# Layer 0 feed-forward norm on the vector engine: normalisation and high/low split of `h` rewritten as one pipelined loop

A Trainium2 kernel in raw Bass, reviewed for correctness before it was run.

## The reference

~~~python
import math
import jax, jax.numpy as jnp
from jax import lax
import numpy as np
D_MODEL = 1024
BATCH = 1
SEQ = 256
DEPTH = 2
DEC_BATCH = 8
DEC_SEQ = 4
PAST_LEN = 2048
PAGE_SIZE = 128
MIX_A = D_MODEL // 2
SSM_GROUP = 16
NG_A = MIX_A // SSM_GROUP
SSM_STATE = 64
MIX_B = D_MODEL - MIX_A
HD_B = 64
NH_B = MIX_B // HD_B
CHUNK = 128
MIX_WIDTH = MIX_A + MIX_B
IN_WIDTH = MIX_A + 2 * MIX_B
D_FF = ((8 * D_MODEL // 3 + 63) // 64) * 64
N_EXPERTS = 8
TOP_K = 2
D_FF_EXPERT = D_FF // 2
N_DENSE = (DEPTH + 1) // 2
N_MOE = DEPTH // 2
EPS = 1e-6
DT_MIN = 1e-3
DT_MAX = 1e-1
kernel_name = "hybrid_s5_gmlp_decoder_step"
def rmsnorm(x, g):
    xf = x.astype(jnp.float32)
    y = xf * lax.rsqrt(jnp.mean(xf * xf, axis=-1, keepdims=True) + EPS)
    return (y * g.astype(jnp.float32)).astype(x.dtype)
def layernorm(x, g, b):
    xf = x.astype(jnp.float32)
    mu = jnp.mean(xf, axis=-1, keepdims=True)
    xc = xf - mu
    var = jnp.mean(xc * xc, axis=-1, keepdims=True)
    y = xc * lax.rsqrt(var + EPS) * g.astype(jnp.float32) + b.astype(jnp.float32)
    return y.astype(x.dtype)
def _cmul(ar, ai, br, bi):
    return ar * br - ai * bi, ar * bi + ai * br
def _scan_combine(e1, e2):
    a1r, a1i, b1r, b1i = e1
    a2r, a2i, b2r, b2i = e2
    ar, ai = _cmul(a2r, a2i, a1r, a1i)
    br, bi = _cmul(a2r, a2i, b1r, b1i)
    return ar, ai, br + b2r, bi + b2i
def s5_mixer(u, h0_re, h0_im, a_re, a_im, log_dt, b_re, b_im, c_re, c_im, d_skip, w_glu, b_glu):
    bsz, L = u.shape[0], u.shape[1]
    uf = u.astype(jnp.float32)
    dt = jnp.exp(log_dt.astype(jnp.float32))[:, None]
    lam_re = a_re.astype(jnp.float32)
    lam_im = a_im.astype(jnp.float32)
    mag = jnp.exp(lam_re * dt)
    ab_re = mag * jnp.cos(lam_im * dt)
    ab_im = mag * jnp.sin(lam_im * dt)
    den = lam_re * lam_re + lam_im * lam_im
    nr = ab_re - 1.0
    q_re = (nr * lam_re + ab_im * lam_im) / den
    q_im = (ab_im * lam_re - nr * lam_im) / den
    bb_re, bb_im = _cmul(q_re[..., None], q_im[..., None],
                         b_re.astype(jnp.float32), b_im.astype(jnp.float32))
    bu_re = jnp.einsum('blgh,gph->blgp', uf, bb_re)
    bu_im = jnp.einsum('blgh,gph->blgp', uf, bb_im)
    i_re, i_im = _cmul(ab_re, ab_im, h0_re.astype(jnp.float32), h0_im.astype(jnp.float32))
    bu_re = bu_re.at[:, 0].add(i_re)
    bu_im = bu_im.at[:, 0].add(i_im)
    lam_b_re = jnp.broadcast_to(ab_re, bu_re.shape)
    lam_b_im = jnp.broadcast_to(ab_im, bu_im.shape)
    _, _, h_re, h_im = lax.associative_scan(_scan_combine, (lam_b_re, lam_b_im, bu_re, bu_im), axis=1)
    y = (jnp.einsum('blgp,ghp->blgh', h_re, c_re.astype(jnp.float32))
         - jnp.einsum('blgp,ghp->blgh', h_im, c_im.astype(jnp.float32))
         + d_skip.astype(jnp.float32) * uf)
    y = jax.nn.gelu(y)
    z = jnp.einsum('blgh,ghk->blgk', y, w_glu.astype(jnp.float32)) + b_glu.astype(jnp.float32)
    out = z[..., :SSM_GROUP] * jax.nn.sigmoid(z[..., SSM_GROUP:])
    return out.reshape(bsz, L, MIX_A).astype(u.dtype), h_re[:, -1], h_im[:, -1]
def sgu_mixer(u, v, w_s, b_s, ln_g, ln_b):
    bsz, L = u.shape[0], u.shape[1]
    u = jax.nn.gelu(u)
    v = layernorm(jax.nn.gelu(v), ln_g, ln_b)
    c = min(L, CHUNK)
    n = L // c
    mask = jnp.tril(jnp.ones((c, c), dtype=bool))
    ws = jnp.where(mask[None], w_s[:, :c, :c], 0.0)
    vc = v.reshape(bsz, n, c, NH_B, HD_B)
    s = jnp.einsum('hqk,bnkhd->bnqhd', ws, vc) + b_s[:, :c].T[None, None, :, :, None]
    out = u * s.reshape(bsz, L, NH_B, HD_B)
    return out.reshape(bsz, L, MIX_B), v
def swiglu(x, wg, wu, wd):
    return (jax.nn.silu(x @ wg) * (x @ wu)) @ wd
def moe_swiglu(x, w_router, b_router, we_gate, we_up, we_down):
    logits = (x @ w_router).astype(jnp.float32) + b_router.astype(jnp.float32)
    top_v, top_i = lax.top_k(logits, TOP_K)
    top_w = jax.nn.softmax(top_v, axis=-1)
    gates = jnp.sum(jax.nn.one_hot(top_i, N_EXPERTS, dtype=jnp.float32) * top_w[..., None], axis=-2)
    out = jnp.zeros(x.shape, jnp.float32)
    for e in range(N_EXPERTS):
        out = out + gates[..., e:e + 1] * swiglu(x, we_gate[e], we_up[e], we_down[e]).astype(jnp.float32)
    return out.astype(x.dtype)
def _trunk(x, h0_re, h0_im, norm_mix, w_in, ssm_a_re, ssm_a_im, ssm_log_dt, ssm_b_re, ssm_b_im,
           ssm_c_re, ssm_c_im, ssm_d, glu_w, glu_b, sgu_w, sgu_b, sgu_ln_g, sgu_ln_b,
           out_norm_a, out_norm_b, w_out, norm_ffn, ffn_w_gate, ffn_w_up, ffn_w_down,
           router_w, router_b, moe_w_gate, moe_w_up, moe_w_down, norm_final):
    bsz, L = x.shape[0], x.shape[1]
    new_re, new_im, new_v = [], [], []
    for layer in range(DEPTH):
        hn = rmsnorm(x, norm_mix[layer])
        z = hn @ w_in[layer]
        ua = z[..., :MIX_A].reshape(bsz, L, NG_A, SSM_GROUP)
        ub = z[..., MIX_A:MIX_A + MIX_B].reshape(bsz, L, NH_B, HD_B)
        vb = z[..., MIX_A + MIX_B:].reshape(bsz, L, NH_B, HD_B)
        ya, hr, hi = s5_mixer(ua, h0_re[layer], h0_im[layer], ssm_a_re[layer], ssm_a_im[layer],
                              ssm_log_dt[layer], ssm_b_re[layer], ssm_b_im[layer],
                              ssm_c_re[layer], ssm_c_im[layer], ssm_d[layer],
                              glu_w[layer], glu_b[layer])
        yb, vn = sgu_mixer(ub, vb, sgu_w[layer], sgu_b[layer], sgu_ln_g[layer], sgu_ln_b[layer])
        ycat = jnp.concatenate([rmsnorm(ya, out_norm_a[layer]), rmsnorm(yb, out_norm_b[layer])], axis=-1)
        x = x + ycat @ w_out[layer]
        hn2 = rmsnorm(x, norm_ffn[layer])
        if layer % 2 == 0:
            j = layer // 2
            f = swiglu(hn2, ffn_w_gate[j], ffn_w_up[j], ffn_w_down[j])
        else:
            j = layer // 2
            f = moe_swiglu(hn2, router_w[j], router_b[j], moe_w_gate[j], moe_w_up[j], moe_w_down[j])
        x = x + f
        new_re.append(hr)
        new_im.append(hi)
        new_v.append(vn)
    y = rmsnorm(x, norm_final)
    return y, jnp.stack(new_re), jnp.stack(new_im), jnp.stack(new_v)
def setup_inputs(seed: int = 0) -> dict:
    key = jax.random.key(seed)
    ks = jax.random.split(key, 40)
    f32 = jnp.float32
    nrm = lambda k, shape, s: (jax.random.normal(k, shape, f32) * s)
    n_idx = jnp.arange(SSM_STATE, dtype=f32)
    inp = {}
    inp['x_prompt'] = nrm(ks[0], (BATCH, SEQ, D_MODEL), 1.0)
    inp['x_sample'] = nrm(ks[1], (DEC_BATCH, DEC_SEQ, D_MODEL), 1.0)
    inp['state_ssm_re'] = nrm(ks[2], (DEPTH, DEC_BATCH, NG_A, SSM_STATE), 0.5)
    inp['state_ssm_im'] = nrm(ks[3], (DEPTH, DEC_BATCH, NG_A, SSM_STATE), 0.5)
    inp['norm_mix'] = 1.0 + nrm(ks[4], (DEPTH, D_MODEL), 0.02)
    inp['w_in'] = nrm(ks[5], (DEPTH, D_MODEL, IN_WIDTH), D_MODEL ** -0.5)
    inp['ssm_a_re'] = -0.5 + nrm(ks[6], (DEPTH, NG_A, SSM_STATE), 0.01)
    inp['ssm_a_im'] = math.pi * n_idx + nrm(ks[7], (DEPTH, NG_A, SSM_STATE), 0.01)
    inp['ssm_log_dt'] = jax.random.uniform(ks[8], (DEPTH, NG_A), f32, math.log(DT_MIN), math.log(DT_MAX))
    inp['ssm_b_re'] = nrm(ks[9], (DEPTH, NG_A, SSM_STATE, SSM_GROUP), (2 * SSM_GROUP) ** -0.5)
    inp['ssm_b_im'] = nrm(ks[10], (DEPTH, NG_A, SSM_STATE, SSM_GROUP), (2 * SSM_GROUP) ** -0.5)
    inp['ssm_c_re'] = nrm(ks[11], (DEPTH, NG_A, SSM_GROUP, SSM_STATE), (2 * SSM_STATE) ** -0.5)
    inp['ssm_c_im'] = nrm(ks[12], (DEPTH, NG_A, SSM_GROUP, SSM_STATE), (2 * SSM_STATE) ** -0.5)
    inp['ssm_d'] = nrm(ks[13], (DEPTH, NG_A, SSM_GROUP), 1.0)
    inp['glu_w'] = nrm(ks[14], (DEPTH, NG_A, SSM_GROUP, 2 * SSM_GROUP), SSM_GROUP ** -0.5)
    inp['glu_b'] = nrm(ks[15], (DEPTH, NG_A, 2 * SSM_GROUP), 0.02)
    inp['sgu_w'] = nrm(ks[16], (DEPTH, NH_B, CHUNK, CHUNK), CHUNK ** -0.5)
    inp['sgu_b'] = 1.0 + nrm(ks[17], (DEPTH, NH_B, CHUNK), 0.02)
    inp['sgu_ln_g'] = 1.0 + nrm(ks[18], (DEPTH, NH_B, HD_B), 0.02)
    inp['sgu_ln_b'] = nrm(ks[19], (DEPTH, NH_B, HD_B), 0.02)
    inp['out_norm_a'] = 1.0 + nrm(ks[20], (DEPTH, MIX_A), 0.02)
    inp['out_norm_b'] = 1.0 + nrm(ks[21], (DEPTH, MIX_B), 0.02)
    inp['w_out'] = nrm(ks[22], (DEPTH, MIX_WIDTH, D_MODEL), MIX_WIDTH ** -0.5)
    inp['norm_ffn'] = 1.0 + nrm(ks[23], (DEPTH, D_MODEL), 0.02)
    inp['ffn_w_gate'] = nrm(ks[24], (N_DENSE, D_MODEL, D_FF), D_MODEL ** -0.5)
    inp['ffn_w_up'] = nrm(ks[25], (N_DENSE, D_MODEL, D_FF), D_MODEL ** -0.5)
    inp['ffn_w_down'] = nrm(ks[26], (N_DENSE, D_FF, D_MODEL), D_FF ** -0.5)
    inp['router_w'] = nrm(ks[27], (N_MOE, D_MODEL, N_EXPERTS), D_MODEL ** -0.5)
    inp['router_b'] = nrm(ks[28], (N_MOE, N_EXPERTS), 0.01)
    inp['moe_w_gate'] = nrm(ks[29], (N_MOE, N_EXPERTS, D_MODEL, D_FF_EXPERT), D_MODEL ** -0.5)
    inp['moe_w_up'] = nrm(ks[30], (N_MOE, N_EXPERTS, D_MODEL, D_FF_EXPERT), D_MODEL ** -0.5)
    inp['moe_w_down'] = nrm(ks[31], (N_MOE, N_EXPERTS, D_FF_EXPERT, D_MODEL), D_FF_EXPERT ** -0.5)
    inp['norm_final'] = 1.0 + nrm(ks[32], (D_MODEL,), 0.02)
    return inp
def reference(x_prompt, x_sample, state_ssm_re, state_ssm_im, norm_mix, w_in, ssm_a_re, ssm_a_im,
              ssm_log_dt, ssm_b_re, ssm_b_im, ssm_c_re, ssm_c_im, ssm_d, glu_w, glu_b, sgu_w, sgu_b,
              sgu_ln_g, sgu_ln_b, out_norm_a, out_norm_b, w_out, norm_ffn, ffn_w_gate, ffn_w_up,
              ffn_w_down, router_w, router_b, moe_w_gate, moe_w_up, moe_w_down, norm_final):
    weights = (norm_mix, w_in, ssm_a_re, ssm_a_im, ssm_log_dt, ssm_b_re, ssm_b_im, ssm_c_re, ssm_c_im,
               ssm_d, glu_w, glu_b, sgu_w, sgu_b, sgu_ln_g, sgu_ln_b, out_norm_a, out_norm_b, w_out,
               norm_ffn, ffn_w_gate, ffn_w_up, ffn_w_down, router_w, router_b, moe_w_gate, moe_w_up,
               moe_w_down, norm_final)
    h0 = jnp.zeros((DEPTH, x_prompt.shape[0], NG_A, SSM_STATE), jnp.float32)
    y_prompt, ssm_re_prompt, ssm_im_prompt, _ = _trunk(x_prompt, h0, h0, *weights)
    y_sample, ssm_re_sample, ssm_im_sample, sgu_v_sample = _trunk(x_sample, state_ssm_re, state_ssm_im, *weights)
    return (y_prompt, y_sample, ssm_re_prompt, ssm_im_prompt, ssm_re_sample, ssm_im_sample, sgu_v_sample)
_drawn_inputs = setup_inputs
def setup_inputs(seed=0):
    import zlib
    import numpy as np
    out = dict(_drawn_inputs(seed))
    spreads = {}
    factors = {'ssm_a_re': 63.54,
     'sgu_ln_g': 8.311,
     'sgu_ln_b': 8.06,
     'router_b': 4.583,
     'norm_final': 20.478,
     'sgu_b': 2.677}
    for name, (base, spread) in spreads.items():
        noise = np.random.default_rng([zlib.crc32(name.encode()), seed]).standard_normal(out[name].shape)
        drawn = base * np.exp(spread * noise) if base else spread * noise
        out[name] = __import__('jax').numpy.asarray(drawn.astype(out[name].dtype))
    for name, factor in factors.items():
        out[name] = (out[name] * factor).astype(out[name].dtype)
    return out
~~~

## The kernel before

This version passed the check below.

Parts that the change does not touch are left out, as marked.

~~~python
from contextlib import ExitStack
import numpy as np
import concourse.bass as bass
from concourse import mybir
F32 = mybir.dt.float32
F32R = mybir.dt.float32r
I32 = mybir.dt.int32
U32 = mybir.dt.uint32
ALU = mybir.AluOpType
ACT = mybir.ActivationFunctionType
AX = mybir.AxisListType
P = 128
DEPTH = 2
DM = 1024
KT = DM // P
BS, LS = 8, 4
NSAMP = BS * LS
NPROMPT = 256
T = NSAMP + NPROMPT
CH = 4
NCS = NSAMP // CH
NCP = NPROMPT // CH
NCH = NCS + NCP
TILES = [(0, NSAMP), (NSAMP, P), (NSAMP + P, P)]
MIX = DM // 2
MT = MIX // P
IN_W = 3 * MIX
NG, GH, NST = 32, 16, 64
NP = NG // 2
NH, HD = 8, 64
QC = 128
FF = 1376
FT = 11
NE = 8
EPS = 1e-6
PIECES = 4
FCH = [(0, 512), (512, 1024), (1024, FF)]
MAXPASS = 3
TAB = MAXPASS * NE + 1
TWO_PI = 6.283185307179586
C1 = 6.28125
C2 = TWO_PI - C1
ROUND = 12582912.0
PI_SAFE = 3.1415925
COLS = {}
_at = 0
for _name, _n in [("norm_mix", 8), ("out_norm_a", 4), ("out_norm_b", 4), ("norm_ffn", 8),
                  ("glu_b1", 4), ("glu_b2", 4), ("ssm_d", 4), ("a_re", 16), ("a_im", 16),
                  ("log_dt", 16)]:
    COLS[_name] = (_at, _n)
    _at += _n
NCOL = _at
X_OUT = [0, 24]
X_DENSE = [8, 16]
X_MOE = 32
NRAW, NSPLIT = 6, 9
HALF_CHUNKS = 33
DENSE = 2 * HALF_CHUNKS
EXP_CHUNKS = 2 * KT + FT
PAIR = 2 * EXP_CHUNKS
AHEAD = 6
SHIFT = 6
assert (DENSE + SHIFT) % NSPLIT == 0 and EXP_CHUNKS % NSPLIT == 0 and DENSE % NRAW == 0 and PAIR % NRAW == 0
POOL_SLOTS = (3, 7)
MPAIRS = 5
# ... lines 66 to 69 left out
PAIR_LOWS = {p: lows_before(DENSE + PAIR, p) - lows_before(DENSE, p) for p in (False, True)}
# ... lines 71 to 74 left out
def build(nc, x_d, consts_d, cols_d, misc_d, w_in_d, w_out_d, b_d, c_d, glu_d, ln_d, wst_d, wss_d,
# ... lines 76 to 78 left out
    with ctx:
        def sb(name, n, dt=F32):
            return ctx.enter_context(nc.sbuf_tensor(name, [P, n], dt))
        def sem(name):
            return ctx.enter_context(nc.semaphore(name))
        def over(*tensors):
            with ExitStack() as inner:
                return [inner.enter_context(nc.sbuf_tensor(name, [P, n], dt)) for name, n, dt in tensors]
        raw, split_g = over(("raw", NRAW * FF, F32), ("split_g", 2 * FF, F32R))
        G = sb("G", KT * IN_W)
        split_u, = over(("split_u", 8 * FF, F32R))
        U = sb("U", KT * FF)
        split_d, = over(("split_d", 8 * FF, F32R))
        D = sb("D", FT * DM)
        Md, = over(("Md", 2 * FT * T + KT * T, F32R))
        Me, = over(("Me", 9632, F32R))
        M = sb("M", 11584)
# ... lines 96 to 100 left out
        misc = sb("misc", 72)
        rs = sb("rs", 2 * T)
        sg = sb("sg", 2 * T)
        fin = sb("fin", 2 * NP * NCS)
# ... lines 105 to 119 left out
        wssv = M[0:NSAMP, 11328:11584].rearrange("p (h t) -> p h t", h=NH)
        def col(l, name, i=0, n=1):
            return cols[:, l * NCOL + COLS[name][0] + i:l * NCOL + COLS[name][0] + i + n]
        w_in = G[:, :].rearrange("p (k f) -> p k f", f=IN_W)
        w_out = D[:, 0:KT * DM].rearrange("p (k f) -> p k f", f=DM)
        BT = U[:, 0:4096].rearrange("p (r n s) -> p r n s", r=2, n=NP)
        CPX = U[:, 4096:9216].rearrange("p (r n s f) -> p r n s f", r=2, n=NP, s=CH + 1)
# ... lines 127 to 134 left out
        BPX = D[:, 0:4096].rearrange("p (r n s f) -> p r n s f", r=2, s=CH, n=NP)
# ... lines 136 to 152 left out
        S = M[:, 4096:6432].rearrange("p (r n c) -> p r n c", r=2, n=NP)
# ... lines 154 to 158 left out
        hid_l = Md[:, FT * T:2 * FT * T].rearrange("p (m t) -> p m t", t=T)
        h_h = Md[:, 2 * FT * T:].rearrange("p (k t) -> p k t", t=T)
        h_l = hbr[:, :].rearrange("p (k t) -> p k t", t=T)
        tok_h = Me[:, 0:3072].rearrange("p (t f) -> p t f", t=3)
        tok_l = Me[:, 3072:6144].rearrange("p (t f) -> p t f", t=3)
# ... lines 164 to 208 left out
        ps = ctx.enter_context(nc.psum_tensor("ps", [P, 8, 512], F32))
# ... lines 210 to 226 left out
        ms_mm = sem("ms_mm")
        sd_ready = sem("sd_ready")
        h_ready = sem("h_ready")
        xadd = sem("xadd")
        dt_ready = sem("dt_ready")
# ... lines 232 to 264 left out
        wo_mm = sem("wo_mm")
        hh_ready = sem("hh_ready")
        hl_ready = sem("hl_ready")
        gu_mm = sem("gu_mm")
        silu_ready = sem("silu_ready")
# ... lines 270 to 317 left out
        def _(sp):
# ... lines 319 to 381 left out
            for k in range(KT):
                if k < NRAW:
                    sp.wait_ge(raw_in[k], last_loads)
                sp.wait_ge(h_ready, 48 + k + 1)
                sp.dma_start(y_d[:, k, :], h[:, k, :]).then_inc(out_done, 16)
            sp.wait_ge(out_done, 16 * KT)
        @block.gpsimd
        def _(pool):
# ... lines 390 to 394 left out
            def low(n, i=None):
# ... lines 396 to 398 left out
                pool.tensor_tensor(lo[0:r, 0:w], raw_slot(n)[0:r, 0:w], hi[0:r, 0:w].bitcast(F32),
                                   ALU.subtract).then_inc(lo_pool, 1)
            for l in range(DEPTH):
                if l:
# ... lines 403 to 420 left out
                while n < NCP:
# ... lines 422 to 428 left out
                    link(pool.tensor_tensor(hi_i, bc(er, n), lo_i, ALU.mult))
                    pool.tensor_tensor(hi_r, hi_r, t1, ALU.subtract)
                    last = pool.tensor_tensor(hi_i, hi_i, t2, ALU.add)
                    n *= 2
# ... lines 433 to 438 left out
                    link(pool.tensor_tensor(sv(16), er, ei, ALU.mult))
                    pool.tensor_tensor(er, sv(14), sv(15), ALU.subtract)
                    link(pool.tensor_tensor(ei, sv(16), sv(16), ALU.add))
                pool.wait_ge(prep_in, 64 * (l + 1))
                link(pool.tensor_scalar(CPX[:, 1, :, 0, :], CPX[:, 1, :, 0, :], -1.0, None, ALU.mult))
                ar, ai = bc(sv(10), 32), bc(sv(11), 32)
                for s in range(CH):
# ... lines 446 to 451 left out
                    pool.tensor_tensor(re1, re1, ct1, ALU.add)
                    last = pool.tensor_tensor(ni1, ni1, ct2, ALU.subtract)
                    if s < CH - 1:
                        link(last)
# ... lines 456 to 483 left out
        def _(act):
# ... lines 485 to 488 left out
            def root(n, b, width, slot):
                act.wait_ge(ms_mm, n + 1)
                act.activation(rs[:, slot * T:(slot + 1) * T], bank(b), ACT.Sqrt, bias=eps[:, 0:1],
                               scale=1.0 / width).then_inc(sd_ready, 1)
            def high(n, i=None):
                r, w = dims(n)
# ... lines 495 to 499 left out
            def hidden_act(hf, p):
                n = (MPAIRS + 1) * hf + p
                nb, r = (2, P) if p < MPAIRS else (1, rows(FT - 1))
                buf = (sg, rs)[n % 2][0:r, 0:nb * T].rearrange("p (b t) -> p b t", b=nb)
                act.wait_ge(chunk_used, HALF_CHUNKS * hf + min(4 * p + 4, 4 * MPAIRS + 2))
                if n >= 2:
# ... lines 506 to 510 left out
            for l in range(DEPTH):
# ... lines 512 to 518 left out
                if l:
                    act.wait_ge(chunk_used, DENSE)
                act.activation(sv(0), col(l, "log_dt", 0, 16), ACT.Exp).then_inc(dt_ready, 1)
                act.wait_ge(th_ready, l + 1)
                act.activation(sv(3), sv(1), ACT.Exp)
# ... lines 524 to 579 left out
                if l == 0:
                    for k in range(KT):
                        act.wait_ge(h_ready, 16 + k + 1)
                        act.activation(h_h[:, k, :], h[:, k, :], ACT.Copy).then_inc(hh_ready, 1)
                    act.wait_ge(wo_mm, 8)
                    for n in range(5, DENSE + NSPLIT):
# ... lines 586 to 649 left out
        def _(pe):
# ... lines 651 to 660 left out
            for l in range(DEPTH):
                mean_sum(h, 0, KT, 0, 24 * l)
                for q in range(MT):
                    for k in range(KT):
                        if q == 0:
                            pe.wait_ge(h_ready, 24 * l + k + 1)
                            pe.wait_ge(w_in_in[k // 4], 16 * (l + 1))
                        mm = pe.matmul(bank(q), w_in[:, k, q * P:(q + 1) * P], h[:, k, :],
# ... lines 669 to 765 left out
                for m in range(KT):
                    if m >= 4:
                        pe.wait_ge(xadd, X_OUT[l] + m - 3)
                    for k in range(KT):
                        if m == 0:
                            pe.wait_ge(h_ready, 24 * l + 8 + k + 1)
                            pe.wait_ge(w_out_in[k // 2], 16 * (l + 1))
                        mm = pe.matmul(bank(m % 4), w_out[:, k, m * P:(m + 1) * P], h[:, k, :],
# ... lines 774 to 776 left out
                if l == 0:
                    for hf in range(2):
                        n = HALF_CHUNKS * hf
                        for p in range(MPAIRS + 1):
# ... lines 781 to 785 left out
                            for z in range(2):
                                for k0 in range(0, KT, nk):
# ... lines 788 to 790 left out
                                    for m in range(nb):
                                        for k in range(nk):
                                            if n == 0 and m == 0 or n == 1 and m == 0:
                                                pe.wait_ge(hl_ready, k0 + k + 1)
                                            f = slice(m * P, m * P + r)
                                            mm = split_mm(ps[0:r, 4 * (p % 2) + 2 * z + m, 0:T],
                                                          w_hi[:, k, f], w_lo[:, k, f],
                                                          h_h[:, k0 + k, :], h_l[:, k0 + k, :],
                                                          k0 + k == 0, k0 + k == KT - 1)
                                    mm.then_inc(chunk_used, 1)
                                    n += 1
                        for kk in range(FT):
# ... lines 803 to 815 left out
                            n += 1
            pe.wait_ge(h_ready, 48)
            for t, (t0, n) in enumerate(TILES):
                for k in range(KT):
# ... lines 820 to 919 left out
        def _(dve):
# ... lines 921 to 925 left out
            def tt(o, a, b, op):
                return dve.tensor_tensor(o, a, b, op)
            def normalise(n, slot, pairs):
                dve.wait_ge(sd_ready, n)
                r = rs[:, slot * T:(slot + 1) * T]
                link(dve.reciprocal(r, r))
                for dst, src, gain in pairs:
                    dve.scalar_tensor_tensor(dst, src, gain, r, ALU.mult, ALU.mult).then_inc(h_ready, 1)
            def add_to_x(k, b):
                tt(x[:, k, :], x[:, k, :], bank(b), ALU.add).then_inc(xadd, 1)
            def low(n, i=None):
                r, w = dims(n)
                hi, lo = split_slot(n)
                dve.wait_ge(hi_done, turn(n + 1, i))
                tt(lo[0:r, 0:w], raw_slot(n)[0:r, 0:w], hi[0:r, 0:w].bitcast(F32), ALU.subtract).then_inc(lo_dve, 1)
            def hidden_dve(hf, p):
                n = (MPAIRS + 1) * hf + p
                nb, r = (2, P) if p < MPAIRS else (1, rows(FT - 1))
                buf = (sg, rs)[n % 2][0:r, 0:nb * T].rearrange("p (b t) -> p b t", b=nb)
                b0 = 4 * (p % 2) + 2
                dve.wait_ge(silu_ready, n + 1)
                tt(buf, buf, ps[0:r, b0:b0 + nb, 0:T], ALU.mult).then_inc(hid_ready, 1)
                dve.wait_ge(hidh_ready, n + 1)
                tt(hid_l[0:r, 2 * p:2 * p + nb, :], buf, hid_h[0:r, 2 * p:2 * p + nb, :].bitcast(F32),
                   ALU.subtract).then_inc(hidl_ready, 1)
            link(dve.memset(eps[:, :], EPS))
            dve.wait_ge(const_in, 48)
            for l in range(DEPTH):
                dve.tensor_scalar(hb2[:, 4 * l:4 * l + 4], col(l, "glu_b2", 0, 4), 0.5, None, ALU.mult)
            for l in range(DEPTH):
                normalise(4 * l + 1, 0, [(h[:, k, :], x[:, k, :], col(l, "norm_mix", k)) for k in range(KT)])
                are, aim = col(l, "a_re", 0, 16), col(l, "a_im", 0, 16)
                dve.wait_ge(dt_ready, l + 1)
                tt(sv(1), are, sv(0), ALU.mult)
                tt(sv(2), aim, sv(0), ALU.mult).then_inc(th_ready, 1)
                dve.wait_ge(th_ready, l + 1)
                link(dve.tensor_scalar(sv(9), sv(2), 1.0 / TWO_PI, ROUND, ALU.mult, ALU.add))
                link(dve.tensor_scalar(sv(9), sv(9), ROUND, None, ALU.subtract))
                link(dve.scalar_tensor_tensor(sv(5), sv(9), -C1, sv(2), ALU.mult, ALU.add))
                link(dve.scalar_tensor_tensor(sv(5), sv(9), -C2, sv(5), ALU.mult, ALU.add))
# ... lines 966 to 977 left out
                link(tt(sv(19), cs, sn, ALU.mult))
                tt(sv(17), sv(17), sv(18), ALU.subtract)
                link(tt(sv(19), sv(19), sv(19), ALU.add))
                tt(sv(20), sv(17), sv(17), ALU.mult)
                tt(sv(21), sv(19), sv(19), ALU.mult)
                link(tt(sv(22), sv(17), sv(19), ALU.mult))
                tt(sv(12), sv(20), sv(21), ALU.subtract)
                link(tt(sv(13), sv(22), sv(22), ALU.add))
                tt(a4[:, 0:NP], sv(4), sv(12), ALU.mult)
                tt(a4[:, NP:2 * NP], sv(4), sv(13), ALU.mult).then_inc(a_ready, 1)
                dve.wait_ge(a_ready, l + 1)
                link(dve.tensor_copy(mag_tab, bc(sv(4), NCP)))
                dve.memset(mag_tab[:, :, 0:1], 0.0)
                dve.tensor_scalar(sv(23), sv(10), -1.0, None, ALU.add)
                tt(sv(24), are, are, ALU.mult)
                link(tt(sv(25), aim, aim, ALU.mult))
                link(tt(sv(24), sv(24), sv(25), ALU.add))
                dve.reciprocal(sv(24), sv(24))
                tt(sv(26), sv(23), are, ALU.mult)
                tt(sv(27), sv(11), aim, ALU.mult)
                tt(sv(28), sv(11), are, ALU.mult)
                link(tt(sv(29), sv(23), aim, ALU.mult))
                tt(sv(26), sv(26), sv(27), ALU.add)
                link(tt(sv(28), sv(28), sv(29), ALU.subtract))
                tt(sv(26), sv(26), sv(24), ALU.mult)
                link(tt(sv(28), sv(28), sv(24), ALU.mult))
                dve.wait_ge(prep_in, 64 * (l + 1))
                for s in range(CH):
                    fr, fi = (bc(sv(26), 32), bc(sv(28), 32)) if s == 0 else (bc(sv(10), 32), bc(sv(11), 32))
                    br, bi = BPX[:, 0, :, max(s - 1, 0), :], BPX[:, 1, :, max(s - 1, 0), :]
                    o_r, o_i = BPX[:, 0, :, s, :], BPX[:, 1, :, s, :]
                    tt(bt1, fi, bi, ALU.mult)
                    link(tt(bt2, fi, br, ALU.mult))
                    tt(o_r, fr, br, ALU.mult)
                    link(tt(o_i, fr, bi, ALU.mult))
                    tt(o_r, o_r, bt1, ALU.subtract)
                    last = tt(o_i, o_i, bt2, ALU.add)
                    if s < CH - 1:
                        link(last)
                    else:
                        last.then_inc(bp_ready, 1)
                link(dve.memset(var[:, :], 1.0))
                dve.wait_ge(mix_in, 112 * (l + 1))
                for t, (_, n) in enumerate(TILES):
                    vt = v[0:n, t, :].rearrange("p (h d) -> p h d", h=NH)
                    m_, v_ = mu[0:n, 8 * t:8 * t + 8], var[0:n, 8 * t:8 * t + 8]
                    dve.wait_ge(v_ready, 3 * l + t + 1)
                    link(dve.tensor_reduce(m_, vt, AX.X, ALU.add))
                    link(dve.tensor_scalar(m_, m_, 1.0 / HD, None, ALU.mult))
                    link(tt(vt, vt, bc(m_, HD), ALU.subtract))
                    sqv = lt[0:n, :].rearrange("p (h d) -> p h d", h=NH)
                    link(tt(sqv, vt, vt, ALU.mult))
                    link(dve.tensor_reduce(v_, sqv, AX.X, ALU.add))
                link(dve.tensor_scalar(var[:, :], var[:, :], 1.0 / HD, EPS, ALU.mult, ALU.add))
                yi, yt = nwt[:, 0:24], nwt[:, 24:48]
                link(dve.tensor_scalar(yi.bitcast(I32), var[:, :].bitcast(I32), 1, None, ALU.logical_shift_right))
                link(dve.tensor_scalar(yi.bitcast(I32), yi.bitcast(I32), -1.0, float(0x5F3759DF), ALU.mult, ALU.add))
                for _ in range(4):
                    link(tt(yt, yi, yi, ALU.mult))
                    link(tt(yt, yt, var[:, :], ALU.mult))
                    link(dve.tensor_scalar(yt, yt, -0.5, 1.5, ALU.mult, ALU.add))
                    link(tt(yi, yi, yt, ALU.mult))
                for t, (_, n) in enumerate(TILES):
                    vt = v[0:n, t, :].rearrange("p (h d) -> p h d", h=NH)
                    link(tt(vt, vt, bc(nwt[0:n, 8 * t:8 * t + 8], HD), ALU.mult))
                    link(tt(v[0:n, t, :], v[0:n, t, :], lng[0:n, :], ALU.mult))
                    tt(v[0:n, t, :], v[0:n, t, :], lnb[0:n, :], ALU.add).then_inc(vn_ready, 1)
                dve.wait_ge(rot_ready, l + 1)
                dve.wait_ge(set_ready, 2 * (l + 1))
                if l:
                    dve.wait_ge(fin_out, 32 * l)
                f_r = fin[:, 0:128].rearrange("p (n c) -> p n c", n=NP)
                f_i = fin[:, 128:256].rearrange("p (n c) -> p n c", n=NP)
                h0r, h0i = S[:, 0, :, 0:NCS], S[:, 1, :, 0:NCS]
                a4r, a4i = bc(a4[:, 0:NP], NCS), bc(a4[:, NP:2 * NP], NCS)
                t8a = lt[:, 0:128].rearrange("p (n c) -> p n c", n=NP)
                t8b = lt[:, 128:256].rearrange("p (n c) -> p n c", n=NP)
                tt(f_r, a4r, h0r, ALU.mult)
                tt(f_i, a4r, h0i, ALU.mult)
                tt(t8a, a4i, h0i, ALU.mult)
                link(tt(t8b, a4i, h0r, ALU.mult))
                tt(f_r, f_r, t8a, ALU.subtract)
                link(tt(f_i, f_i, t8b, ALU.add))
                def v4(ap):
                    return ap.rearrange("p (n c) -> p n c", n=4)
                for q in range(MT):
                    if q:
                        dve.wait_ge(st_ready, 4 * l + q)
                    dve.wait_ge(s_ready, 4 * l + q + 1)
                    n4 = slice(4 * q, 4 * q + 4)
                    sr, si = sraw[0][:, n4, NCS:NCH], sraw[1][:, n4, NCS:NCH]
                    cr, ci = rot[:, 0, n4, :], rot[:, 1, n4, :]
                    tt(f_r[:, n4, :], f_r[:, n4, :], sraw[0][:, n4, 0:NCS], ALU.add)
                    tt(f_i[:, n4, :], f_i[:, n4, :], sraw[1][:, n4, 0:NCS], ALU.add)
                    tt(v4(wr), sr, cr, ALU.mult)
                    link(tt(v4(tmp), si, ci, ALU.mult))
                    link(tt(wr, wr, tmp, ALU.add))
                    tt(v4(wi), si, cr, ALU.mult)
                    link(tt(v4(tmp), sr, ci, ALU.mult))
                    link(tt(wi, wi, tmp, ALU.subtract))
                    mg = mag_tab[:, n4, :].rearrange("p n c -> p (n c)")
                    dve.tensor_tensor_scan(wr, mg, wr, 0.0, ALU.mult, ALU.add)
                    link(dve.tensor_tensor_scan(wi, mg, wi, 0.0, ALU.mult, ALU.add))
                    or_, oi = S[:, 0, n4, NCS + 1:NCH + 1], S[:, 1, n4, NCS + 1:NCH + 1]
                    tt(or_, v4(wr), cr, ALU.mult)
                    link(tt(v4(tmp), v4(wi), ci, ALU.mult))
                    link(tt(or_, or_, v4(tmp), ALU.subtract))
                    tt(oi, v4(wi), cr, ALU.mult)
                    link(tt(v4(tmp), v4(wr), ci, ALU.mult))
                    tt(oi, oi, v4(tmp), ALU.add).then_inc(st_ready, 1)
                    if q == 1:
                        dve.wait_ge(k_mm, l + 1)
                        for pp in range(4):
                            a, b = 32 * pp, 32 * pp + 32
                            last = dve.tensor_copy(Kt[a:b, :, :, a:b],
                                                   ps[a:b, 0, :].rearrange("p (q s f) -> p q s f", q=MT, s=CH))
                        link(last)
                        for k in range(MT):
                            last = dve.scalar_tensor_tensor(Kt[:, k, 0, :], ident, col(l, "ssm_d", k), Kt[:, k, 0, :],
                                                            ALU.mult, ALU.add)
                        last.then_inc(k_ready, 1)
                dve.wait_ge(st_ready, 4 * (l + 1))
                dve.tensor_copy(finp[:, 0:NP], S[:, 0, :, NCH])
                dve.tensor_copy(finp[:, NP:2 * NP], S[:, 1, :, NCH]).then_inc(fin_ready, 1)
                for ft in range(MT):
                    dve.wait_ge(sgu_mm, 4 * l + ft + 1)
                    dve.wait_ge(ub_ready, 4 * l + ft + 1)
                    tt(ub[:, ft, :], ub[:, ft, :], bank(4 + ft), ALU.mult).then_inc(yb_ready, 1)
                for q in range(MT):
                    dve.wait_ge(th2_ready, 4 * l + q + 1)
                    s_ = sg[:, (q % 2) * T:(q % 2 + 1) * T]
                    link(dve.tensor_scalar(s_, s_, 0.5, 0.5, ALU.mult, ALU.add))
                    dve.scalar_tensor_tensor(ua[:, q, :], bank(1 if q % 2 == 0 else 3), col(l, "glu_b1", q), s_,
                                             ALU.add, ALU.mult).then_inc(ya_ready, 1)
                dve.wait_ge(ya_ready, 4 * (l + 1))
                dve.wait_ge(yb_ready, 4 * (l + 1))
                for slot, n in ((1, 2), (0, 3)):
                    dve.wait_ge(sd_ready, 4 * l + n)
                    last = dve.reciprocal(rs[:, slot * T:(slot + 1) * T], rs[:, slot * T:(slot + 1) * T])
                link(last)
                for k in range(KT):
                    src, gain = (ua, "out_norm_a") if k < MT else (ub, "out_norm_b")
                    slot = 0 if k < MT else 1
                    dve.scalar_tensor_tensor(h[:, k, :], src[:, k % MT, :], col(l, gain, k % MT),
                                             rs[:, slot * T:(slot + 1) * T],
                                             ALU.mult, ALU.mult).then_inc(h_ready, 1)
                for n in range(0 if l else 5):
                    if not by_pool(n):
                        low(n)
                for m in range(KT):
                    dve.wait_ge(wo_mm, 8 * l + m + 1)
                    add_to_x(m, m % 4)
                dve.wait_ge(xadd, X_OUT[l] + 8)
                normalise(4 * l + 4, 0, [(h[:, k, :], x[:, k, :], col(l, "norm_ffn", k)) for k in range(KT)])
                if l == 0:
                    for k in range(KT):
                        dve.wait_ge(hh_ready, k + 1)
                        tt(h_l[:, k, :], h[:, k, :], h_h[:, k, :].bitcast(F32), ALU.subtract).then_inc(hl_ready, 1)
                    for n in range(5, DENSE + NSPLIT):
                        if n >= NSPLIT:
                            hf, c = divmod(n - NSPLIT, HALF_CHUNKS)
                            if c < 4 * MPAIRS and c % 4 == 3:
                                hidden_dve(hf, c // 4)
                            elif c == 4 * MPAIRS + 1:
                                hidden_dve(hf, MPAIRS)
                            elif c == HALF_CHUNKS - 1:
                                for m in range(KT):
                                    if m < KT - 1:
                                        dve.wait_ge(dn_mm, (KT - 1) * hf + m + 1)
                                    else:
                                        dve.wait_ge(chunk_used, HALF_CHUNKS * (hf + 1))
                                    dve.wait_ge(xadd, X_DENSE[0] + 8 * hf)
                                    add_to_x(m, m)
                        if n < DENSE and not by_pool(n):
                            low(n)
                    dve.wait_ge(xadd, X_DENSE[1] + 8)
            for ap in (small[:, :], postab[:, :], gatetab[:, :]):
                last = dve.memset(ap, 0.0)
            link(last)
            for n in range(3):
                low(DENSE + n)
            dve.wait_ge(lg_mm, 1)
            for t, (_, n) in enumerate(TILES):
                last = tt(lg[0:n, t, :], ps[0:n, 0, 8 * t:8 * t + 8], rb[0:n, :], ALU.add)
            link(last)
            for t, (_, n) in enumerate(TILES):
                last = dve.max(m8[0:n, t, :], lg[0:n, t, :])
            link(last)
            for t, (_, n) in enumerate(TILES):
                dve.max_index(ixv[0:n, t, :], m8[0:n, t, :], lg[0:n, t, :])
            tt(cn, m8[:, :, 1], m8[:, :, 0], ALU.subtract).then_inc(d_ready, 1)
            dve.wait_ge(e_ready, 1)
            dve.wait_ge(d_ready, 1)
            link(dve.tensor_scalar(w0, e1, 1.0, None, ALU.add))
            link(dve.reciprocal(w0, w0))
            link(tt(w1, w0, e1, ALU.mult))
            i8 = iota[:, 0:NE]
            for t, (_, n) in enumerate(TILES):
                last = dve.tensor_copy(ixf[0:n, t, 0:2], ixv[0:n, t, 0:2])
            link(last)
            for t, (_, n) in enumerate(TILES):
                i0, i1 = ixf[0:n, t, 0:1], ixf[0:n, t, 1:2]
                dve.tensor_scalar(mask[0:n, t, :], i8[0:n, :], i0, None, ALU.is_equal)
                last = dve.tensor_scalar(r8[0:n, t, :], i8[0:n, :], i1, None, ALU.is_equal)
            link(last)
            for t, (_, n) in enumerate(TILES):
                tt(mask[0:n, t, :], mask[0:n, t, :], r8[0:n, t, :], ALU.add).then_inc(mask_ready, 1)
            for t, (_, n) in enumerate(TILES):
                last = dve.tensor_scalar(gts[0:n, t, :], i8[0:n, :], ixf[0:n, t, 0:1], w0[0:n, t:t + 1],
                                         ALU.is_equal, ALU.mult)
            link(last)
            for t, (_, n) in enumerate(TILES):
                last = dve.scalar_tensor_tensor(gts[0:n, t, :], r8[0:n, t, :], w1[0:n, t:t + 1], gts[0:n, t, :],
                                                ALU.mult, ALU.add)
            link(last)
            for n in range(6):
                t, f = n // 2, slice((n % 2) * 512, (n % 2 + 1) * 512)
                w = TILES[t][1]
                dve.wait_ge(tokh_ready, n + 1)
                tt(tok_l[0:w, t, f], ps[0:w, n + 1, :], tok_h[0:w, t, f].bitcast(F32),
                   ALU.subtract).then_inc(tokl_ready, 1)
            dve.wait_ge(mask_ready, 3)
            dve.wait_ge(pos_mm, 1)
            link(dve.tensor_reduce(cn[:, 0:1], ps[:, 7, 24:32], AX.X, ALU.max))
            dve.tensor_scalar(cn[:, 1:2], cn[:, 0:1], 128.0, 4.0, ALU.is_gt, ALU.mult)
            link(dve.tensor_scalar(cn[:, 2:3], cn[:, 0:1], 256.0, 4.0, ALU.is_gt, ALU.mult))
            link(tt(cn[:, 1:2], cn[:, 1:2], cn[:, 2:3], ALU.add))
            dve.tensor_scalar(ni_sb[:, :], cn[:, 1:2], 4.0, None, ALU.add).then_inc(ni_ready, 1)
            for t, (_, n) in enumerate(TILES):
                link(dve.tensor_scalar(r8[0:n, t, :], mask[0:n, t, :], 1000.0, -1000.0, ALU.mult, ALU.add))
                link(tt(r8[0:n, t, :], r8[0:n, t, :], ps[0:n, 7, 8 * t:8 * t + 8], ALU.add))
                for r in range(MAXPASS):
                    dve.tensor_scalar(pos[0:n, t, NE * r:NE * r + NE], r8[0:n, t, :], -128.0 * r, None, ALU.add)
                    last = dve.tensor_copy(gat[0:n, t, NE * r:NE * r + NE], gts[0:n, t, :])
            link(last)
            dve.memset(gslot, 0.0).then_inc(zero_ready, 1)
            dve.memset(sgt.bitcast(F32), 0.0).then_inc(sgt_ready, 1)
            def one_hots(i):
                for t, (_, n) in enumerate(TILES):
                    last = dve.tensor_scalar(oh[0:n, t, :], iota[0:n, :], pos[0:n, t, bass.ds(i, 1)], None,
                                             ALU.is_equal)
                last.then_inc(oh_ready, 1)
            def gated_one_hots(i):
                for t, (_, n) in enumerate(TILES):
                    last = dve.tensor_scalar(goh[0:n, t, :], iota[0:n, :], pos[0:n, t, bass.ds(i, 1)],
                                             gat[0:n, t, bass.ds(i, 1)], ALU.is_equal, ALU.mult)
                last.then_inc(goh_ready, 1)
            def gathered_dve(wait):
                for b in range(2):
                    dve.wait_ge(hgh_ready, wait(b + 1))
                    o = slice(4 * b, 4 * b + 4)
                    tt(hg_l[:, o, :], ps[:, 6 + b, :].rearrange("p (k s) -> p k s", s=P),
                       hg_h[:, o, :].bitcast(F32), ALU.subtract).then_inc(hgl_ready, 1)
            def output_dve(wait):
                for b in range(2):
                    f = slice(512 * b, 512 * b + 512)
                    dve.wait_ge(yeh_ready, wait(b + 1))
                    dve.scalar_tensor_tensor(ye_l[:, f], ps[:, 6 + b, :], gslot, ye_h[:, f].bitcast(F32),
                                             ALU.mult, ALU.subtract).then_inc(yel_ready, 1)
            def add_scattered(k, sc, before):
                dve.wait_ge(sc_mm, sc)
                dve.wait_ge(xadd, before)
                add_to_x(k, 6 + k % 2)
            one_hots(0)
            for n in range(3, AHEAD):
                if not by_pool(DENSE + n):
                    low(DENSE + n)
            gathered_dve(lambda b: b)
            dve.wait_ge(ni_ready, 1)
            dve.wait_ge(zero_ready, 1)
            turns = dve.value_load(ni_sb[0:1, 0:1], min_val=NE // 2, max_val=MAXPASS * NE // 2)
            scatter_at = {2 * k + 1 + NSPLIT: k for k in range(KT - 1)}
            scatter_at[2 * KT - 2 + NSPLIT] = KT - 1
            with dve.Fori(0, turns) as i:
                for a in range(2):
                    for c in range(AHEAD, EXP_CHUNKS + AHEAD):
                        n = DENSE + EXP_CHUNKS * a + c
                        if c == NSPLIT - 1:
                            output_dve(lambda b: per_expert(i, a, 2, b))
                        if c in scatter_at:
                            k = scatter_at[c]
                            add_scattered(k, per_expert(i, a, 8, k + 1), per_expert(i, a, 8, X_MOE - 8 + k + 1))
                        if c == 12:
                            one_hots(i * 2 + (a + 1))
                        if c == 14:
                            gated_one_hots(i * 2 + a)
                        if c == 15 + NSPLIT:
                            for b, (f0, f1) in enumerate(FCH):
                                dve.wait_ge(esilu_ready, per_expert(i, a, 3, b + 1))
                                if b < 2:
                                    dve.wait_ge(egu_mm, per_expert(i, a, 2, b + 1))
                                else:
                                    dve.wait_ge(chunk_used, turn(n - NSPLIT + 1, i))
                                tt(he[:, f0:f1], he[:, f0:f1], ps[:, 3 + b, 0:f1 - f0], ALU.mult).then_inc(he_ready, 1)
                            gathered_dve(lambda b: per_expert(i, a, 2, 2 + b))
                            for b in range(3):
                                dve.wait_ge(heth_ready, per_expert(i, a, 3, b + 1))
                                m = 4 if b < 2 else 2
                                o = slice(4 * b, 4 * b + m)
                                lo_ = tt(het_l[:, o, :], ps[:, b, 0:m * P].rearrange("p (k s) -> p k s", s=P),
                                         het_h[:, o, :].bitcast(F32), ALU.subtract)
                                if b == 2:
                                    r = rows(FT - 1)
                                    lo_ = tt(het_l[0:r, FT - 1, :], ps[0:r, 2, 2 * P:3 * P],
                                             het_h[0:r, FT - 1, :].bitcast(F32), ALU.subtract)
                                lo_.then_inc(hetl_ready, 1)
                            dve.wait_ge(gtr_mm, per_expert(i, a, 1, 1))
# ... lines 1285 to 1291 left out
            dve.wait_ge(xadd, turns * 16 + (X_MOE + 8))
            normalise(9, 0, [(h[:, k, :], x[:, k, :], cols[:, DEPTH * NCOL + k:DEPTH * NCOL + k + 1])
                             for k in range(KT)])
def _by_feature(a, n):
# ... lines 1296 to 1303 left out
def kernel(**inputs):
# ... lines 1305 to 1317 left out
    for l in range(DEPTH):
        b = w["glu_b"][l]
        cols += [_by_feature(w["norm_mix"][l], KT), _by_feature(w["out_norm_a"][l], MT),
                 _by_feature(w["out_norm_b"][l], MT), _by_feature(w["norm_ffn"][l], KT),
                 _by_feature(b[:, :GH].reshape(-1), MT), _by_feature(b[:, GH:].reshape(-1), MT),
                 _by_feature(w["ssm_d"][l].reshape(-1), MT),
# ... lines 1324 to 1358 left out
    for name, a in d.items():
        a = np.ascontiguousarray(a)
        arrays[f"in_{name}"] = a
        args.append(nc.dram_tensor(f"in_{name}", list(a.shape), F32, kind="ExternalInput").ap())
    outs = {"y": (P, KT, T), "sp": (DEPTH, P, 2 * NP), "ss": (DEPTH, P, 2 * NP * NCS), "vn": (DEPTH, NSAMP, MIX)}
    for name, shape in outs.items():
        args.append(nc.dram_tensor(f"out_{name}", list(shape), F32, kind="ExternalOutput").ap())
# ... lines 1366 to 1377 left out
~~~

## The change

In layer 0 the normalised activations `h` are split into a rounded high part `h_h`, made by the scalar engine, and a remainder `h_l`, made by the vector engine, for the split-precision dense matmuls. The vector engine used to normalise all eight feature blocks before it computed any remainder. The new loop runs one block ahead: it normalises block k, then subtracts block k-1 while the scalar engine rounds block k. The tensor engine can then begin its first dense chunk sooner, and layer 1 keeps the plain `normalise` call.

~~~diff
--- before.py
+++ after.py
@@ -1127,13 +1127,22 @@
                 for m in range(KT):
                     dve.wait_ge(wo_mm, 8 * l + m + 1)
                     add_to_x(m, m % 4)
                 dve.wait_ge(xadd, X_OUT[l] + 8)
-                normalise(4 * l + 4, 0, [(h[:, k, :], x[:, k, :], col(l, "norm_ffn", k)) for k in range(KT)])
-                if l == 0:
-                    for k in range(KT):
-                        dve.wait_ge(hh_ready, k + 1)
-                        tt(h_l[:, k, :], h[:, k, :], h_h[:, k, :].bitcast(F32), ALU.subtract).then_inc(hl_ready, 1)
+                if l:
+                    normalise(4 * l + 4, 0, [(h[:, k, :], x[:, k, :], col(l, "norm_ffn", k)) for k in range(KT)])
+                else:
+                    for k in range(KT + 1):
+                        if k < KT:
+                            if k == 0:
+                                dve.wait_ge(sd_ready, 4)
+                                link(dve.reciprocal(rs[:, 0:T], rs[:, 0:T]))
+                            dve.scalar_tensor_tensor(h[:, k, :], x[:, k, :], col(l, "norm_ffn", k), rs[:, 0:T],
+                                                     ALU.mult, ALU.mult).then_inc(h_ready, 1)
+                        if k:
+                            dve.wait_ge(hh_ready, k)
+                            tt(h_l[:, k - 1, :], h[:, k - 1, :], h_h[:, k - 1, :].bitcast(F32),
+                               ALU.subtract).then_inc(hl_ready, 1)
                     for n in range(5, DENSE + NSPLIT):
                         if n >= NSPLIT:
                             hf, c = divmod(n - NSPLIT, HALF_CHUNKS)
                             if c < 4 * MPAIRS and c % 4 == 3:
~~~

## The check

The check is the build for the chip, then a run in the instruction-level simulator with its race detector on. The run must end, and the outputs must be finite and agree with the reference within bounds. The ways it can end:

A. it passes
B. a data race: two accesses to the same memory (SBUF, PSUM or DRAM) that nothing orders, a PSUM bank conflict among them
C. a semaphore race: a wait that different increments can meet, or an increment or clear that is not ordered with a wait and can change what the wait sees
D. deadlock or hang: instructions wait on each other for ever, whether the build finds the cycle, the simulator stops, or the run times out
E. NaN or inf turns up in an output or on the way
F. wrong values: finite, but they differ from the reference by more than the check allows
G. a read of memory that was never written or still holds another tile's data, or an access out of bounds
H. the build refuses the kernel: no space, an operand or instruction that the hardware rules do not allow, or a check of the builder such as low-precision accumulation
I. the chip stops the program with an error

## The review, before the run

**Deadlock.** This comes first, because vector-engine waits now sit between producers that the scalar engine needs.
- At trip k (1 to 8) the vector engine waits `hh_ready >= k`. By then it has issued blocks 0 to min(k, 7).
- The scalar engine's k-th copy waits `h_ready` at 16 + k, which is the increment of block k-1, issued one trip earlier.
- Trip 1 needs `hh_ready` 1, hence `h_ready` 17, which block 0 gives. Trip 8 needs 8, hence 24, which block 7 gives.
- The copies come before the scalar engine's `act.wait_ge(wo_mm, 8)` and its chunk loop. In the shown code they depend on nothing from later blocks, so no cycle forms.

**Counts.**
- `h_ready` gains 8 in the mix norm, 8 in the output norm and 8 here, so it is 24 after layer 0. Layer 1 still waits from `24 * l`. The total is 48 at `pe.wait_ge(h_ready, 48)`.
- `hl_ready` still gets eight increments. The k-th comes from block k-1, which matches `pe.wait_ge(hl_ready, k0 + k + 1)`.
- `sd_ready` 4 equals `4 * l + 4` at l = 0. Layer 1 waits for 8, as before.
- Each of these increments comes from one engine in program order.

**Read after write on the vector engine.** The Trainium skill's page on VectorE perf modes says the pipeline drain alone does not make a same-engine dependency safe. The subtraction reads `h[:, k - 1, :]`, written two vector instructions earlier. The wait on `hh_ready` k closes it: block k-1 completes, raises `h_ready`, the scalar copy runs, and only then does the subtraction start. The same wait covers its read of `h_h[:, k - 1, :]`. The in-place reciprocal of `rs[:, 0:T]` keeps its `link` before the first multiply.

**Concurrent access to `h`.** While the scalar engine copies block k-1, the vector engine may write block k. These are disjoint slices, and the old order allowed the same overlap. The old readers of `h` are finished: the `w_out` matmuls through the eight `wo_mm` waits.

**Aliasing of `h_l`.** It views `hbr`, whose allocation is not shown. This deserves the least trust, because `h_l` writes now precede later normalisations. A clash would need `hbr` to overlap an operand those still read: `x`, `cols` or `rs[:, 0:T]`. `x` and `cols` stay live after this point and the old code wrote `h_l` too, so overlap would already have damaged them. `rs` has its own `sb("rs", 2 * T)`, which alone does not rule out an overlap. If `hbr` aliased `h` block for block, each write would still follow that block's copy.

**Reuse of `rs` and `sg`.** `hidden_act` writes these after `chunk_used` reaches at least 4. Chunk 1 (`n == 1 and m == 0`) takes the upper k blocks, so chunk 4 implies `hl_ready` 8. That increment follows the last multiply and subtraction, so no multiply still reads `rs`.

**PSUM.** The tensor engine can now write bank 0 after `hl_ready` 1, while normalisation continues. The last `add_to_x` reads of banks 0 to 3 are covered by `dve.wait_ge(xadd, X_OUT[l] + 8)`. The scalar engine's square-root read is covered by `sd_ready` 4. Both waits precede the loop, and the loop touches only SBUF.

**Weights.** The lows for chunks 0 to 4 are still issued before this block. The lows from chunk 5 still follow it.

**Shapes, indices and numerics.** Trip 8 skips the multiply, so index 8 is never used. Trip 0 skips the subtraction, so index -1 is never used. Operands, gains, dtypes and arithmetic match the old calls, and every `h_l` block is written once before the tensor engine reads it.

Chances: A 95%, B 1.5%, C 0.5%, D 1%, E 0.3%, F 0.8%, G 0.4%, H 0.4%, I 0.1%.

Forecast: A.

## The result

The version passed the check.

## Why

The change moves instructions within the vector engine and removes no external wait from before any of them. In the old code the multiplies came after `sd_ready` 4 and waited on nothing else, and the subtractions waited on `hh_ready`. Each instruction still has those waits before it, and the multiplies of blocks 2 to 7 now also stand behind `hh_ready` waits for earlier blocks. So each `h_l` write still follows the same work on other engines as before. Only its place among the vector engine's own multiplies is new.

**No cycle.** In code order, trip k issues the multiply of block k and then reaches `dve.wait_ge(hh_ready, k)`. The scalar engine's matching copy sits behind `act.wait_ge(h_ready, 16 + k + 1)` in its own zero-based loop. Its k-th copy therefore needs `h_ready` 16 + k, which block k-1 supplied one trip earlier. Trip 8 needs the eighth copy, which needs `h_ready` 24, given by block 7 in trip 7.

A wait written as `k + 1` would have held through trip 7. At trip 8 it would have asked for `hh_ready` 9, and the shown code makes only eight such increments, so the vector engine would have stopped for good (not run).

**The last remainder.** `for k in range(KT + 1)` gives the extra trip that subtracts block 7. With `range(KT)`, `hl_ready` would end at 7. The tensor engine's second chunk reaches `pe.wait_ge(hl_ready, k0 + k + 1)` with value 8 and would wait for ever (not run).

**Order within a block.** The chain is the multiply of block k-1, `h_ready`, the scalar copy, `hh_ready` k, then the subtraction. That one wait orders both of its inputs, `h[:, k - 1, :]` and `h_h[:, k - 1, :]`. Waiting for `k - 1` instead would have left the read of `h_h` unordered with the scalar copy (not run).

**The reciprocal.** `link(dve.reciprocal(rs[:, 0:T], rs[:, 0:T]))` stays before the first multiply, behind `dve.wait_ge(sd_ready, 4)`. This is what `normalise(4 * l + 4, 0, ...)` did at l = 0. The body of `link` is in lines left out, but it is called once here, as before.

**Earlier start of the tensor engine.** Its first dense matmul can now run while later blocks are being normalised. Its banks are free: `dve.wait_ge(xadd, X_OUT[l] + 8)` covers the residual reads and `sd_ready` 4 covers the square-root read. The first stands before the loop and the second before the first multiply, at trip 0, so `hl_ready` 1 carries both. The scalar engine reuses `sg` only after `chunk_used` 4 and `rs` only after `chunk_used` 8. The second chunk already needs `hl_ready` 8, so by then every multiply has read `rs[:, 0:T]`.

**Totals.** `h_ready` still gains eight here and reaches 24, so the waits based on `24 * l` and the wait for 48 hold. `hl_ready` and `hh_ready` each gain eight as before. The operands of every instruction match the old ones, so the values do not change.

**What the evidence does not settle.** The allocation of `hbr`, behind `h_l`, is not printed. The earlier pass makes a harmful overlap with `x`, `cols` or `h` implausible, and this pass agrees. No run shows whether the new order is faster.

## On a chip

The pass does not show that a chip gains time from the earlier start of the tensor engine, nor that its float32r rounding matches the simulator's; nothing shown bears on either. The Trainium skill's page on VectorE perf modes reports stale reads when one vector instruction reads what the one just before it wrote, with no semaphore between. The subtraction's read of `h` has a semaphore wait in the code, `dve.wait_ge(hh_ready, k)`; the reciprocal before the first multiply keeps its `link`, whose body is not shown.

## The review in hindsight

The forecast was right. The deciding step was counting trips 1 and 8 of the `hh_ready` wait against the scalar engine's `h_ready` wait, together with the finding that the wait on `hh_ready` k covers both inputs of the subtraction.

Two statements are inexact. The first is that `h[:, k - 1, :]` is "written two vector instructions earlier". In issue order, block 1's multiply is followed by block 0's subtraction and block 2's multiply before block 1's subtraction. The distance is two only at trips 1 and 8 and three at trips 2 to 7. It does no harm, because the semaphore and not the distance orders the pair. The second is "Both waits precede the loop": the `sd_ready` wait stands inside the loop, at trip 0. It does no harm either, because it still comes before the first multiply and so before the first `hl_ready` increment.

The `hbr` worry was handled by going through possible overlaps one by one. A shorter step closes the part about other engines: in the old code the multiplies waited on nothing after `sd_ready` 4, so letting `h_l` writes go ahead of some of them removed no external wait before any `h_l` write. Only overlaps with the multiplies' own operands then needed the argument about the old version.

## What to carry to other kernels

When two loops on one engine are merged into a pipelined one, list the external waits before each instruction in both versions; if none has gone, still check same-engine order, possible cycles, semaphore counts, and what an engine released earlier by a moved increment may now touch while the rest of the loop is running. Count the first and last trips of the skewed loop against the other engine's waits, since a slip of one can show only on the drain trip. A read of what the same vector engine wrote a few instructions earlier needs an explicit drain or a semaphore path, which may run through another engine.
